# A change to a kernel

A Trainium2 kernel in raw Bass. Each change is traced through the code before it is run; then its result is given, and at the end why.

## The inputs

From the reference program:

~~~python
D_MODEL = 2048
BATCH = 1
SEQ = 256
DEPTH = 1
CHUNK = 64
N_MEM = 256
MIX_WIDTH = D_MODEL
W_A = MIX_WIDTH // 2
G_A = 8
GA_DIM = W_A // G_A
SGU_BLOCK = 128
W_B = MIX_WIDTH - W_A
H_B = 8
DH_B = W_B // H_B
Q_BLOCK = 128
X_HEADS = 4
X_DH = D_MODEL // X_HEADS
D_FF = 5632
EPS = 1e-6
kernel_name = "hybrid_sgu_stickbreak_macaron_block"
_drawn_inputs = setup_inputs
def setup_inputs(seed: int = 0) -> dict:
    key = jax.random.key(seed)
    ks = jax.random.split(key, 32)
    f32 = jnp.float32
    def w(k, shape, fan_in):
        return jax.random.normal(k, shape, f32) * (fan_in ** -0.5)
    def gain(k, shape):
        return 1.0 + 0.05 * jax.random.normal(k, shape, f32)
    L = DEPTH
    return {
        "x": jax.random.normal(ks[0], (BATCH, SEQ, D_MODEL), f32),
        "mem": jax.random.normal(ks[1], (BATCH, N_MEM, D_MODEL), f32),
        "ffn1_norm": gain(ks[2], (L, D_MODEL)),
        "ffn1_w_in": w(ks[3], (L, D_MODEL, 2 * D_FF), D_MODEL),
        "ffn1_w_out": w(ks[4], (L, D_FF, D_MODEL), D_FF),
        "mix_norm": gain(ks[5], (L, D_MODEL)),
        "w_mix_in": w(ks[6], (L, D_MODEL, 2 * W_A + 3 * W_B), D_MODEL),
        "ln_v_gain": gain(ks[7], (L, W_A)),
        "ln_v_bias": 0.02 * jax.random.normal(ks[8], (L, W_A), f32),
        "spatial_w": w(ks[9], (L, G_A, SGU_BLOCK, SGU_BLOCK), SGU_BLOCK),
        "spatial_b": 1.0 + 0.1 * jax.random.normal(ks[10], (L, G_A, SGU_BLOCK), f32),
        "gnorm_a": gain(ks[11], (L, W_A)),
        "gnorm_b": gain(ks[12], (L, W_B)),
        "w_mix_out": w(ks[13], (L, MIX_WIDTH, D_MODEL), MIX_WIDTH),
        "cross_norm": gain(ks[14], (L, D_MODEL)),
        "mem_norm": gain(ks[15], (L, D_MODEL)),
        "w_cq": w(ks[16], (L, D_MODEL, D_MODEL), D_MODEL),
        "w_ckv": w(ks[17], (L, D_MODEL, 2 * D_MODEL), D_MODEL),
        "w_co": w(ks[18], (L, D_MODEL, D_MODEL), D_MODEL),
        "ffn2_norm": gain(ks[19], (L, D_MODEL)),
        "ffn2_w_in": w(ks[20], (L, D_MODEL, 2 * D_FF), D_MODEL),
        "ffn2_w_out": w(ks[21], (L, D_FF, D_MODEL), D_FF),
        "final_norm": gain(ks[22], (D_MODEL,)),
    }
def setup_inputs(seed=0):
    import zlib
    import numpy as np
    out = dict(_drawn_inputs(seed))
    spreads = {}
    factors = {'ln_v_gain': 3.582,
     'ln_v_bias': 8.0,
     'cross_norm': 8.0,
     'mem_norm': 8.0,
     'ffn2_norm': 4.025}
    for name, (base, spread) in spreads.items():
        noise = np.random.default_rng([zlib.crc32(name.encode()), seed]).standard_normal(out[name].shape)
        drawn = base * np.exp(spread * noise) if base else spread * noise
        out[name] = __import__('jax').numpy.asarray(drawn.astype(out[name].dtype))
    for name, factor in factors.items():
        out[name] = (out[name] * factor).astype(out[name].dtype)
    return out
~~~

## The kernel

This version passes the check below. Parts that the changes do not touch are left out, as marked.

~~~python
from contextlib import ExitStack
import concourse.bass as bass
from concourse import mybir
from concourse.alu_op_type import AluOpType as ALU
P = 128
D = 2048
TOK = 256
FF = 5632
W_GROUP = 1024
HEADS_B = 8
EPS = 1e-6
CH = 512
NT = TOK // P
UK = 2
RING = 4
DC = D // CH
KT = D // P
U8 = KT // UK
# ... lines 19 to 23 left out
PAIR = 2 * U8
FAST = 3
def pair_order():
    plain = [(0, u) for u in range(FAST, U8)] + [(1, u) for u in range(FAST, U8)]
    order = []
    for s in range(FAST):
        order += [("fast", s), ("fast", s)] + plain[:2]
        plain = plain[2:]
    return order + plain
# ... lines 33 to 40 left out
ADDED_AT = 12
# ... lines 42 to 47 left out
OUT_PAIR = 2 * U22
OUT_FAST = 8
OUT_LEAD = 4
def out_order():
    plain = [(0, u) for u in range(OUT_FAST, U22)] + [(1, u) for u in range(OUT_FAST, U22)]
    order, plain = plain[:OUT_LEAD], plain[OUT_LEAD:]
    for s in range(OUT_FAST):
        order += [("fast", s), ("fast", s)] + plain[:2]
        plain = plain[2:]
    return order + plain
OUT_ORDER = out_order()
# ... lines 59 to 80 left out
TURNS = [("hid1", FJ), ("h1", DC), ("qk", 4), ("ya0", 1), ("ya1", 1), ("ck0", 1), ("yb0", 1),
# ... lines 82 to 92 left out
GAIN_AT = {}
# ... lines 94 to 96 left out
FIRST_GAIN = GAIN_AT["ffn1_norm"]
STAGED = [("qk", 4), ("ck", DC), ("cq", DC)]
RESIDUAL = [("x", 1), ("h1", DC), ("h2", DC), ("h3", DC), ("out", DC)]
# ... lines 100 to 114 left out
FIRST_PAIR = ([(side, u) for u in range(5) for side in range(2)] + [(0, u) for u in range(5, U8)]
# ... lines 116 to 125 left out
def slot_loads(base, slot):
    n, at = 0, 0
    while at < base:
        length = U8
        for out_base in (FFN1_OUT, FFN2_OUT):
            if out_base <= at < out_base + DC * U22:
                length = OUT_PAIR
        n += len(range(slot, length, RING))
        at += length
    return n
def encoder_block(nc, x, x_cols, mem, mem_cols, first_cols, ws_cols, ffn1_w_in, ffn1_w_out, w_mix_in,
# ... lines 137 to 143 left out
    with ctx:
        def sb(name, shape, dt=f32, scope=ctx):
            return scope.enter_context(nc.sbuf_tensor(name, shape, dt))
        def sem(name):
            return ctx.enter_context(nc.semaphore(name))
# ... lines 149 to 180 left out
        raw = sb("raw", [P, RING, UK, CH])
        w_hi = sb("w_hi", [P, RING, UK, CH], f32r)
        w_lo = sb("w_lo", [P, RING, UK, CH], f32r)
# ... lines 184 to 191 left out
        with ExitStack() as region:
            x_t = sb("x_t", [P, KT, TOK], f32, region)
        with ExitStack() as region:
            mem_t = sb("mem_t", [P, KT, TOK], f32, region)
        with ExitStack() as region:
            hid_hi = sb("hid_hi", [P, FKT - KT, TOK], f32r, region)
            hid_lo = sb("hid_lo", [P, FKT - KT, TOK], f32r, region)
        with ExitStack() as region:
            sb("early_hid_hi", [P, FKT - KT - 4, TOK], f32r, region)
            mix_lo += [sb(f"mix_lo{s}", [P, 3, P], f32r, region) for s in range(1, FAST)]
            sb("gap_hid", [P, 4 * TOK - (FAST - 1) * 3 * P], f32, region)
            sb("early_hid_lo", [P, FKT - KT - 4, TOK], f32r, region)
# ... lines 204 to 209 stand in the diff
            uv = sb("uv", [P, NT, 2 * W_GROUP], f32, region)
            with ExitStack() as inner:
                ws_hi = sb("ws_hi", [P, 8, P], f32r, inner)
                ws_lo = sb("ws_lo", [P, 8, P], f32r, inner)
                gv_hi = sb("gv_hi", [P, NT, CH], f32r, inner)
                gv_lo = sb("gv_lo", [P, NT, CH], f32r, inner)
            with ExitStack() as inner:
# ... lines 217 to 223 left out
                with ExitStack() as late:
                    sp_hi = sb("sp_hi", [P, 2, 384], f32r, late)
# ... lines 226 to 258 left out
        out_t_lo = {"hid1": [out_t_lo_part[:, i] for i in range(3)],
                    "hid2": [b_hi[:, 0:2].rearrange("p k n -> p (k n)"), b_hi[:, 2:4].rearrange("p k n -> p (k n)"),
                             b_lo[:, 0:2].rearrange("p k n -> p (k n)")]}
        out_turn = {"hid1": 0, "hid2": 1}
        def out_count(hid, s):
            return OUT_FAST * out_turn[hid] + s + 1
        w_loaded = [sem(f"w_loaded{r}") for r in range(RING)]
        w_hi_done = sem("w_hi_done")
        w_lo_done = sem("w_lo_done")
        w_used = sem("w_used")
        minus_hi = sem("minus_hi")
        lo_added = sem("lo_added")
        t_full = sem("t_full")
        sent = sem("sent")
        fetched = sem("fetched")
        turned = sem("turned")
        t_hi = sem("t_hi")
        t_read = sem("t_read")
        aux_full = sem("aux_full")
        aux_read = sem("aux_read")
        o_hi = sem("o_hi")
# ... lines 280 to 379 left out
        block = ctx.enter_context(nc.Block())
        def rate(u, length):
            return len(range(u % RING, length, RING))
# ... lines 383 to 386 left out
        def fast_done(base):
            return base + PAIR * (FJ - 1) + FAST_END
        late_pairs = FJ - 1 - DC
        def added_count(base, j):
            return (late_pairs if fast_pairs[base] else 0) - DC + j
        def loads_of(base, j, p):
            return 16 * (slot_loads(base, p % RING) + p // RING + rate(p, PAIR) * j) + 16
        @block.sync
        def _(eng):
            def load(w, index, first, u, wait=True):
                if wait:
                    eng.wait_ge(w_lo_done, first + (u - RING + 1))
                elif u < HALVED:
                    eng.dma_start(raw[:, u, 0], w[u, :, 0:CH]).then_inc(first_w_in[u], 16)
                    eng.dma_start(raw[:, u, 1], w[u, :, CH:2 * CH]).then_inc(w_loaded[u], 16)
                    return
                eng.dma_start(raw[:, u % RING].rearrange("p k n -> p (k n)"),
                              w[bass.ds(index, 1)].rearrange("a p n -> p (a n)")
                              ).then_inc(w_loaded[u % RING], 16)
# ... lines 406 to 417 left out
            def chunk(w, index, base, late=None, early=None, first=False, last=None,
                      before=None):
                for u in range(U8):
                    for turn, at in ((late, 0), (early, 2)):
# ... lines 422 to 440 left out
            def ffn_in(w, base, hid, late=None, last=None):
                if base == FFN1_IN:
                    for p in range(2 * U8):
                        if p and p in X_AT:
                            load_x_t(X_AT.index(p))
                        load(w, p, base, p, wait=p >= RING)
# ... lines 447 to 451 left out
                else:
                    chunk(w, 0, base, late=late, last=last)
                    chunk(w, U8, base + U8, before=last)
                for turned_here, pairs in ((True, (1, DC + 1)), (False, (DC + 1, FJ))):
                    with eng.Fori(*pairs) as j:
                        for p in range(PAIR):
# ... lines 458 to 461 left out
                            load(w, PAIR * j + p, base + PAIR * j, p)
# ... lines 463 to 469 left out
            def ffn_out(w, base, hid, in_base, name):
                for u in range(U22):
                    if u == RING:
                        eng.wait_ge(w_used, fast_done(in_base))
                    if RING <= u < RING + DC:
                        h_again(in_base, u - RING)
# ... lines 476 to 480 left out
                for u in range(U22):
                    if name is not None and u == U8:
                        send(number(TURNS, name), stage[:], res_done, number(RESIDUAL, name) + 1)
                    if name is not None and u == U8 + 2:
                        fetch(number(TURNS, name))
                    load(w, U22 + u, base, U22 + u)
                for p in range(OUT_PAIR):
                    if name is not None and p == OUT_SEND_AT:
                        send(number(TURNS, name, 1), stage[:], res_done, number(RESIDUAL, name, 1) + 1)
                    if name is not None and p == OUT_FETCH_AT:
# ... lines 491 to 494 left out
            for c in range(10):
                late = None
                if c == 0:
                    late = (number(TURNS, "h1", 2), stage[:], res_done, number(RESIDUAL, "h1", 2) + 1)
                if 6 <= c <= 9:
                    late = (number(TURNS, "qk", c - 6), stage[:], staged, number(STAGED, "qk", c - 6) + 1)
                if c == 6:
                    eng.wait_ge(sq_done, number(SQUARES, "mem", DC - 1) + 1)
                chunk(w_mix_in, U8 * c, MIX_IN + U8 * c, late=late,
# ... lines 504 to 509 left out
            for c in range(2 * DC):
                late = early = None
                if c <= 1:
                    early = (number(TURNS, f"ya{c}"), uv[:, :, CH * c:CH * c + CH], ya_done, 3)
                if c >= DC + 2:
                    k = c - DC - 2
                    late = keys(k)
                    early = (number(TURNS, f"yb{k}"), vb[:, :, CH * k:CH * k + CH], yb_done, 5)
                chunk(w_ckv, U8 * c, CKV + U8 * c, late=late, early=early)
            for c in range(DC):
                chunk(w_mix_out, U8 * c, MIX_OUT + U8 * c, late=from_h("h2", c - 2) if c >= 2 else keys(2 + c))
            for c in range(DC):
                chunk(w_cq, U8 * c, CQ + U8 * c,
                      late=from_h("h2", DC - 2) if c == 0 else queries(c - 2) if c >= 2 else None)
# ... lines 524 to 533 left out
            ffn_in(ffn2_w_in, FFN2_IN, "hid2", late=from_h("h3", DC - 2), last=from_h("h3", DC - 1))
# ... lines 535 to 544 left out
        @block.gpsimd
        def _(eng):
# ... lines 547 to 576 left out
                for t in range(NT):
                    last = eng.tensor_tensor(v[:, t], v[:, t], row_gain[:, 1, cols], ALU.add)
                last.then_inc(v_affine, 1)
            def load_mem(q):
                if q:
                    eng.wait_ge(sq_done, number(SQUARES, "mem", q - 1) + 1)
                eng.dma_start(memq[:], mem[0, :, q * CH:(q + 1) * CH].rearrange("(t p) n -> p t n", p=P)
                              ).then_inc(mem_in, 16)
# ... lines 585 to 592 stand in the diff
            eng.wait_ge(out_t_used, out_count("hid1", OUT_FAST - 1))
            eng.dma_start(row_gain[:, 0], ln_v_gain[0:1, :].broadcast_to([P, W_GROUP])
                          ).then_inc(ln_in, 16)
            eng.dma_start(row_gain[:, 1], ln_v_bias[0:1, :].broadcast_to([P, W_GROUP])
                          ).then_inc(ln_in, 16)
            rstd_of("h1", NT)
            eng.wait_ge(w_used, MIX_IN)
# ... lines 600 to 632 left out
                eng.wait_ge(out_stat, t + 1)
                eng.tensor_tensor(rstd[:, k, 0:1], tot[:, k, 0:1], minus_half[:, 0:1], ALU.pow
                                  ).then_inc(out_rstd, 1)
        @block.scalar
        def _(eng):
            steps = [0]
            def chain(ins):
# ... lines 640 to 650 stand in the diff
                if gain is None:
                    eng.activation(dst, src, ACT.Copy).then_inc(t_hi, 1)
                    return
                for i in range(4):
                    last = eng.activation(dst[:, i], src[:, i], ACT.Copy,
                                          scale=gains[:, bass.ds(gain + i, 1)])
                last.then_inc(t_hi, 1)
            def x_hi(u):
                eng.wait_ge(x_t_in[u], 16)
                for k in range(UK * u, UK * u + UK):
                    last = eng.activation(a_hi[:, k], x_t[:, k], ACT.Copy,
                                          scale=gains[:, GAIN_AT["ffn1_norm"] + k:
                                                      GAIN_AT["ffn1_norm"] + k + 1])
                last.then_inc(t_hi, 1)
            def mem_part_hi(q):
                eng.wait_ge(mem_t_in[q], 16)
                for k in range(4 * q, 4 * q + 4):
                    last = eng.activation(b_hi[:, k], mem_t[:, k], ACT.Copy,
                                          scale=gains[:, GAIN_AT["mem_norm"] + k:
                                                      GAIN_AT["mem_norm"] + k + 1])
                last.then_inc(mem_hi, 1)
            def squares(name, n, src):
                if name != "x" or n > 0:
                    eng.wait_ge(sq_done, number(SQUARES, name) + n)
                for t in range(NT):
# ... lines 676 to 678 left out
                    eng.activation(junk[:], src[:, t], ACT.Square, scale=OUT_SCALE if name == "out" else 1.0,
# ... lines 680 to 684 left out
            def to_stage(first, acc_at, rs, free, count):
                eng.wait_ge(w_used, first + U8)
                eng.wait_ge(free, count)
                for t in range(NT):
                    last = eng.activation(stage[:, t], acc[:, NT * acc_at + t], ACT.Copy,
                                          scale=rstd[:, stat(rs), t:t + 1])
                last.then_inc(staged, 1)
            def mix_parts_hi(base, s, hi, used):
                eng.wait_ge(mix_ready, FAST * (fast_pairs[base] > 0) + s + 1)
                eng.activation(mix_hi[s][:], stage4[:, 2:4].rearrange("p a (b n) -> p (a b) n", b=2)[:, 0:3],
                               ACT.Copy)
                eng.wait_ge(w_used, base + used)
                eng.activation(hi[:, UK * s, P:TOK], stage4[:, 3, P:TOK], ACT.Copy).then_inc(mix_hi_done, 1)
            def ffn_in(base, rs, first, hid, first_hi):
                def silu(gate_used):
# ... lines 700 to 702 left out
                    for t in range(NT):
                        last = eng.activation(stage[:, t], acc[:, t], ACT.Silu,
                                              scale=rstd[:, stat(rs), t:t + 1])
                    last.then_inc(silu_done, 1)
                def fast_hi(j, s):
                    p = FAST_AT[s]
                    eng.wait_ge(t1_done, fast_count(base, j, s) + 1)
                    split(base, j, p, PAIR)
                    split(base, j, p + 1, PAIR)
                    eng.wait_ge(t_summed, fast_count(base, j, s) + 1)
                    if s:
                        eng.wait_ge(t_used, fast_count(base, j, s))
                    eng.activation(t_hi_part[:], t_raw[:], ACT.Copy).then_inc(t_hi_done, 1)
                def pair(j, hid_dst):
                    for s in range(FAST):
                        fast_hi(j, s)
# ... lines 719 to 728 stand in the diff
                    split(base, j, PAIR - 2, PAIR)
                    eng.wait_ge(gate_added, fast_pairs[base] + j)
                    for t in range(NT):
                        last = eng.activation(stage[:, t], stage[:, t], ACT.Silu,
                                              scale=rstd[:, stat(rs), t:t + 1])
                    last.then_inc(silu_done, 1)
                    split(base, j, PAIR - 1, PAIR)
                    if hid_dst is not None:
                        fill_hi(turned, number(TURNS, hid) + j, hid_dst, src=turned_hid)
# ... lines 738 to 742 left out
            def ffn_out(base, hid, name, x_hi_of, h_hi, gain):
                for u in range(U22):
                    split(base, 0, u, OUT_PAIR)
# ... lines 746 to 749 left out
                for u in range(U22):
                    split(base, 0, U22 + u, OUT_PAIR)
# ... lines 752 to 754 left out
                    if u == U8 + 1 and h_hi is not None:
                        fill_hi(turned, number(TURNS, name) + 1, h_hi[:, 0:4], gain)
                    if u - 1 in OUT_MIX_AT:
# ... lines 758 to 760 left out
                        eng.activation(out_mix(mix_to[0], s), parts[:, 0:3], ACT.Copy)
                        eng.wait_ge(w_used, base + U22 + s + 1)
                        eng.activation(x_hi_of[:, UK * s, P:TOK], parts[:, 3], ACT.Copy).then_inc(out_mix_hi_done, 1)
                for p in range(OUT_PAIR):
                    if p in OUT_FAST_AT:
                        s = OUT_FAST_AT.index(p)
                        eng.wait_ge(out_t1_done, out_count(hid, s))
                        split(base + 2 * U22, 0, p, OUT_PAIR)
                        split(base + 2 * U22, 0, p + 1, OUT_PAIR)
# ... lines 770 to 772 left out
                        eng.activation(out_t_hi[:], out_t_raw[:], ACT.Copy).then_inc(out_t_hi_done, 1)
                    elif p - 1 not in OUT_FAST_AT:
                        split(base + 2 * U22, 0, p, OUT_PAIR)
# ... lines 776 to 778 left out
                    if p == OUT_TURN_AT + 1 and h_hi is not None:
                        eng.wait_ge(out_t_used, out_count(hid, 2))
                        fill_hi(turned, number(TURNS, name, 1) + 1, h_hi[:, 4:8], gain + 4, src=stage4)
                    if p == OUT_FAST_END + 2:
                        eng.wait_ge(out_t_used, out_count(hid, OUT_FAST - 1))
                        eng.activation(copy_p1, sum_p1, ACT.Copy).then_inc(out_p1_copied, 1)
# ... lines 785 to 791 left out
            eng.activation(nmax[:, 0:1], ones[:, 0:1], ACT.Copy).then_inc(act_self, 1)
            steps[0] += 1
            eng.activation(first_exp[:], ones[:, 0:1], ACT.Silu)
            def first_pair_of_x(silu):
                for p in range(2 * U8):
                    if p == 0:
                        eng.wait_ge(first_w_in[0], 16)
                        eng.activation(w_hi[:, 0, 0], raw[:, 0, 0], ACT.Copy).then_inc(first_hi, 1)
                        eng.wait_ge(gains_in, 16)
                        eng.wait_ge(x_t_in[0], 16)
                        eng.activation(a_hi[:, 1], x_t[:, 1], ACT.Copy,
                                       scale=gains[:, FIRST_GAIN + 1:FIRST_GAIN + 2]).then_inc(t_hi, 1)
                        eng.wait_ge(w_loaded[0], 16)
                        eng.activation(w_hi[:, 0, 1], raw[:, 0, 1], ACT.Copy).then_inc(w_hi_done, 1)
# ... lines 806 to 808 left out
                    if p < HALVED:
                        eng.wait_ge(first_w_in[p], 16)
                        eng.activation(w_hi[:, p, 0], raw[:, p, 0], ACT.Copy).then_inc(first_hi, 1)
                        eng.wait_ge(w_loaded[p], 16)
                        eng.activation(w_hi[:, p, 1], raw[:, p, 1], ACT.Copy).then_inc(w_hi_done, 1)
                        continue
                    split(FFN1_IN, p // U8, p % U8, wait=p >= RING)
# ... lines 816 to 826 left out
            def gelu(c, done):
                eng.wait_ge(w_used, done)
                for t in range(NT):
                    last = eng.activation(uv[:, t, MIX_COLS[c]:MIX_COLS[c] + CH], acc[:, NT * (c % 2) + t],
                                          ACT.Gelu_apprx_tanh, scale=rstd[:, stat("h1"), t:t + 1])
                last.then_inc(gelu_done, 1)
            for c in range(10):
                first = MIX_IN + U8 * c
                for u in range(U8):
                    split(MIX_IN, c, u)
# ... lines 837 to 841 left out
                    if u == 0 and c == 4:
                        eng.wait_ge(ws_done, 1)
                        eng.activation(ws_hi[:], ws_t[:], ACT.Copy).then_inc(ws_hi_done, 1)
                    if u == 4 and 4 <= c <= 5:
# ... lines 846 to 850 left out
                        eng.activation(gv_hi[:], uv[:, :, at:at + CH], ACT.Copy).then_inc(gv_hi_done, 1)
# ... lines 852 to 871 left out
            for c in range(2 * DC):
                first = CKV + U8 * c
                for u in range(U8):
                    split(CKV, c, u)
                    if u == 2 and c == 0:
                        eng.activation(first_exp[:], ones[:, 0:1], ACT.Exp)
                    if u == 0 and c == 0:
                        eng.activation(tri_r[:], tri[:], ACT.Copy).then_inc(sums_ready, 1)
                        eng.activation(ones_r[:], ones[:], ACT.Copy).then_inc(sums_ready, 1)
# ... lines 881 to 893 left out
                    if u == 5 and c < 4:
                        eng.wait_ge(z_done, c + 1)
                        chain(eng.activation(sp[:], z[:], ACT.Abs))
                        chain(eng.activation(sp[:], sp[:], ACT.Exp, scale=-1.0))
                        eng.activation(sp[:], sp[:], ACT.Ln, bias=ones[:, 0:1]).then_inc(log_done, 1)
                    if u == 6 and c < 4:
                        eng.wait_ge(sp_masked, c + 1)
                        eng.activation(sp_hi[:], sp[:], ACT.Copy).then_inc(sp_hi_done, 1)
# ... lines 902 to 907 left out
            for c in range(DC):
                for u in range(U8):
                    split(MIX_OUT, c, u)
# ... lines 911 to 916 left out
            def exponentials(head):
                eng.wait_ge(nmax_done, head + 1)
                for t in range(NT):
                    last = eng.activation(prob[:, t], aux4[:, t], ACT.Exp, bias=nmax[:, t:t + 1],
                                          scale=float(CH) ** -0.5, accum_out=esum[:, t:t + 1])
                last.then_inc(prob_exp, 1)
            def keys_hi(head):
                eng.wait_ge(w_used, CQ)
                eng.wait_ge(turned, number(TURNS, f"ck{head}") + 1)
                eng.activation(k_hi(head), mem_k[:, 4 * head:4 * head + 4], ACT.Copy).then_inc(k_hi_done, 1)
            def values_hi(head):
                eng.wait_ge(w_used, CQ)
                eng.wait_ge(val_done, number(VALUES, "cv", head) + 1)
                eng.activation(v_hi(head), mem_v[:, :, CH * head:CH * head + CH], ACT.Copy
# ... lines 931 to 935 left out
            def prob_t_hi(head):
                eng.wait_ge(aux_full, AUX.index(f"pt{head}") + 1)
                eng.activation(p_hi[:], aux4[:, 2:4], ACT.Copy).then_inc(p_hi_done, 1)
            def head_out_hi(head):
                eng.wait_ge(aux_full, AUX.index(f"o{head}") + 1)
                eng.activation(a_hi[:, 4 * head:4 * head + 4], aux4, ACT.Copy).then_inc(o_hi, 1)
            for c in range(DC):
                for u in range(U8):
                    split(CQ, c, u)
# ... lines 945 to 971 left out
            for u in range(2 * U8):
                split(CO, 0, u)
# ... lines 974 to 991 left out
            for c in range(2, DC):
                for u in range(U8):
                    split(CO, c, u)
# ... lines 995 to 1000 left out
            def first_pair_of_h3(silu):
                for p in range(2 * U8):
                    split(FFN2_IN, p // U8, p % U8)
# ... lines 1004 to 1017 left out
            def last_square(t, count, cols):
# ... lines 1019 to 1021 left out
                eng.activation(junk[:, cols], h[:, t, slice(D - CH + cols.start, D - CH + cols.stop)],
                               ACT.Square, scale=OUT_SCALE, accum_out=out_sq[:, t, DC:DC + 1]
# ... lines 1024 to 1026 left out
            for n in range(DC):
# ... lines 1028 to 1030 left out
                eng.activation(h[:, 0, n * CH:(n + 1) * CH], src, ACT.Copy,
                               scale=rstd[:, stat("out0"), 0:1]).then_inc(out_act, 1)
# ... lines 1033 to 1035 left out
            chain(eng.activation(h[:, 1, cols], h[:, 1, cols], ACT.Copy, scale=rstd[:, stat("out1"), 0:1]))
            eng.dma_start(out[0, P:2 * P, cols], h[:, 1, cols]).then_inc(out_stored, 16)
        @block.vector
        def _(eng):
# ... lines 1040 to 1044 left out
            def split(u, count, units=1):
                eng.wait_ge(w_hi_done, count + 1)
                eng.tensor_tensor(w_lo[:, u % RING], raw[:, u % RING], w_hi[:, u % RING].bitcast(f32),
                                  ALU.subtract).then_inc(w_lo_done, units)
            def fill_lo(split_fill, dst, hi, gain=None, src=tp[:]):
                eng.wait_ge(t_hi, split_fill + 1)
                if gain is None:
# ... lines 1052 to 1081 left out
            def residual(done, acc_at, n, scale=1.0):
                eng.wait_ge(w_used, done)
                cols = h[:, :, bass.ds(CH * n, CH)]
                eng.scalar_tensor_tensor(out=cols, in0=acc[:, bass.ds(NT * acc_at, NT), :], scalar=scale,
# ... lines 1086 to 1114 left out
            def ffn_in(base, rs, first, hid, first_hi, first_lo):
                def up_drained(j):
                    eng.wait_ge(gate_read, silus[base] + 1 + j)
                    eng.wait_ge(w_used, base + PAIR + PAIR * j)
# ... lines 1119 to 1152 left out
                def pair(j, hi, lo):
# ... lines 1154 to 1171 left out
                    eng.wait_ge(w_used, base + PAIR * j + GATE_END)
# ... lines 1173 to 1187 left out
                eng.sem_inc(gate_read, 1)
# ... lines 1189 to 1193 left out
            def ffn_out(base, hidden, hid, name, hi, lo, gain):
# ... lines 1195 to 1225 left out
                def chunk_residual(n):
                    eng.wait_ge(w_used, base + U22 * (n + 1))
                    eng.wait_ge(sent, 16 * number(TURNS, hid, FJ - 1) + (16 * n + 16 if hi is not None else 16))
# ... lines 1229 to 1256 left out
                def sums_of_weights(s):
# ... lines 1258 to 1260 left out
                    for at in (p, p + 1):
                        eng.wait_ge(w_loaded[at % RING], 16 * (slot_loads(first, at % RING) + at // RING + 1))
# ... lines 1263 to 1330 left out
            eng.sem_inc(res_done, 1)
            def first_pair_of_x():
                for p in range(2 * U8):
                    if p == 0:
                        eng.tensor_scalar(a_hi[:, 0], first_x, gains[:, FIRST_GAIN:FIRST_GAIN + 1], None, ALU.mult
                                          ).then_inc(first_x_hi, 1)
                        for k, src, ready in ((0, first_x, first_x_hi), (1, x_t[:, 1], t_hi)):
# ... lines 1338 to 1342 left out
                            eng.wait_ge((first_hi, w_hi_done)[k], 1)
# ... lines 1344 to 1348 left out
                    if p < HALVED:
# ... lines 1350 to 1352 left out
                        eng.wait_ge(w_hi_done, p + 1)
                        eng.tensor_tensor(w_lo[:, p, 1], raw[:, p, 1], w_hi[:, p, 1].bitcast(f32),
                                          ALU.subtract).then_inc(w_lo_done, 1)
                        continue
                    split(p, p)
# ... lines 1358 to 1392 left out
            def gate_half(half):
# ... lines 1394 to 1402 left out
                eng.sem_inc(ya_done, 1)
                eng.sem_inc(aux_read, 1)
            for c in range(10):
                first = MIX_IN + U8 * c
                for u in range(U8):
                    split(u, first + u)
# ... lines 1409 to 1468 left out
            for c in range(2 * DC):
                first = CKV + U8 * c
                for u in range(U8):
                    if u == 6 and c < 4:
                        masked_softplus(c)
                    split(u, first + u)
# ... lines 1475 to 1478 left out
                    if u == 1 and 1 <= c <= 4:
# ... lines 1480 to 1486 left out
                        eng.sem_inc(ex_done, 1)
                        eng.sem_inc(aux_read, 1)
# ... lines 1489 to 1501 left out
                    if u == 3 and 1 <= c <= 4:
# ... lines 1503 to 1508 left out
                        eng.sem_inc(yb_done, 1)
                        eng.sem_inc(aux_read, 1)
# ... lines 1511 to 1516 left out
                    if u == 5 and c < 4:
                        eng.wait_ge(aux_full, AUX.index(f"z{c}") + 1)
                        chain(eng.tensor_scalar(z[:], aux[:, :, 0:384], P ** -0.5, None, ALU.mult))
                        eng.sem_inc(z_done, 1)
                        eng.sem_inc(aux_read, 1)
# ... lines 1522 to 1530 left out
            for c in range(DC):
                first = MIX_OUT + U8 * c
                for u in range(U8):
                    split(u, first + u)
# ... lines 1535 to 1546 left out
            def normalise(head):
# ... lines 1548 to 1552 left out
                eng.sem_inc(prob_done, 1)
                eng.sem_inc(aux_read, 1)
# ... lines 1555 to 1578 left out
            for c in range(DC):
                first = CQ + U8 * c
                for u in range(U8):
                    split(u, first + u)
# ... lines 1583 to 1614 left out
            for u in range(2 * U8):
                split(u, CO + u)
# ... lines 1617 to 1630 left out
            for c in range(2, DC):
                for u in range(U8):
                    split(u, CO + U8 * c + u)
# ... lines 1634 to 1640 left out
            def first_pair_of_h3():
                for p in range(2 * U8):
                    split(p % U8, FFN2_IN + p)
# ... lines 1644 to 1699 left out
        @block.tensor
        def _(eng):
            def products(unit, slot, k_of, acc_at, start, stop):
                eng.wait_ge(w_lo_done, unit + 1)
                for i in range(UK):
                    x_hi, x_lo = k_of(i)
                    for t in range(NT):
                        dst = acc[:, bass.ds(NT * acc_at + t, 1), :]
                        rows = slice(t * P, (t + 1) * P)
                        eng.matmul(dst, x_hi[:, rows], w_hi[:, slot, i], start=start and i == 0,
                                   stop=False)
                        eng.matmul(dst, x_hi[:, rows], w_lo[:, slot, i], start=False, stop=False)
                        last = eng.matmul(dst, x_lo[:, rows], w_hi[:, slot, i], start=False,
                                          stop=stop and i == UK - 1)
                last.then_inc(w_used, 1)
            def unit_d(first, u, hi, lo, acc_at):
                products(first + u, u % RING,
# ... lines 1717 to 1722 left out
            def ffn_in(base, hi, lo, first):
# ... lines 1724 to 1730 left out
                def ring_block(p, i):
                    return w_hi[:, p % RING, i], w_lo[:, p % RING, i]
                def sum_block(i):
                    return t_hi_part[:, i], t_lo_part[:, i]
                def fast(j, s):
                    p = FAST_AT[s]
                    unit = base + PAIR * j + p
# ... lines 1738 to 1740 left out
                    three(sum_p1, block_of(UK * s, 0), ring_block(p, 1), start, stop)
                    three(sum_p5, s1, ring_block(p, 0), start, stop).then_inc(w_used, 1)
                    eng.wait_ge(t_lo_done, fast_count(base, j, s) + 1)
                    three(sum_p7, s3, sum_block(0), start, stop)
                    three(sum_p6, s2, sum_block(1), start, stop)
                    three(acc[:, 1], block_of(UK * s + 1, 1), sum_block(2), start, False).then_inc(t_used, 1)
                    eng.wait_ge(w_lo_done, unit + 2)
                    three(acc[:, 0], block_of(UK * s + 1, 0), ring_block(p + 1, 0), start, False)
# ... lines 1749 to 1756 stand in the diff
                        eng.wait_ge(w_lo_done, base + PAIR * j + p + 1)
# ... lines 1758 to 1765 stand in the diff
                eng.wait_ge(silu_done, silus[base] + 1)
                eng.wait_ge(mix_lo_done, FAST * (fast_pairs[base] > 0) + FAST)
# ... lines 1768 to 1778 stand in the diff
                def unit(n, u, acc_at):
                    products(base + U22 * n + u, (U22 * n + u) % RING, lambda i: k_tile(UK * u + i), acc_at,
                             u == 0, u == U22 - 1)
                eng.wait_ge(gate_read, silus[in_base] + FJ)
                for u in range(U22):
                    if u == 0 or UK * u % 4 == 0 and UK * u // 4 in LATE_CHUNKS:
                        eng.wait_ge(t_read, number(FILLS, hid, UK * u // 4 if u else DC - 1) + 1)
# ... lines 1786 to 1798 left out
                def ring_block(p, i):
                    return w_hi[:, p % RING, i], w_lo[:, p % RING, i]
                def sum_block(i):
                    return out_t_hi[:, i], out_t_lo[hid][i]
                def fast(s):
# ... lines 1804 to 1812 left out
                    three(sum_p1, block_of(UK * s, 0), ring_block(p, 1), start, stop)
                    three(sum_p5, s1, ring_block(p, 0), start, stop).then_inc(w_used, 1)
                    eng.wait_ge(w_lo_done, first + p + 2)
                    three(acc[:, 0], block_of(UK * s + 1, 0), ring_block(p + 1, 0), False, stop)
                    if s == 0:
                        eng.wait_ge(res_done, number(RESIDUAL, name, 1) + 1)
                    three(acc[:, NT], block_of(UK * s, 1), ring_block(p + 1, 1), start, False).then_inc(w_used, 1)
# ... lines 1820 to 1823 left out
                def plain(p):
                    side, u = OUT_ORDER[p]
                    eng.wait_ge(w_lo_done, first + p + 1)
                    for i in range(UK):
                        for t in range(NT):
                            start = i == 0 and (p == 0 or p == OUT_UP_START and t == 1)
                            stop = side == 1 and u == U22 - 1 and i == UK - 1
                            last = three(acc[:, NT * side + t], block_of(UK * u + i, t), ring_block(p, i), start, stop)
                    last.then_inc(w_used, 1)
                eng.wait_ge(res_done, number(RESIDUAL, name, 0) + 1)
                for p in range(OUT_PAIR - (RING if name == "out" else 0)):
                    if p in OUT_FAST_AT:
                        fast(OUT_FAST_AT.index(p))
                    elif OUT_ORDER[p][0] != "fast":
                        plain(p)
# ... lines 1839 to 1841 left out
                for t in range(NT):
                    rows = slice(t * P, (t + 1) * P)
                    dst = acc[:, NT * (n % 2) + t]
                    def last_products(tiles, cols, to, start=False, stop=False):
                        for k in tiles:
# ... lines 1847 to 1851 left out
                            eng.matmul(to, x_hi[:, rows], w_hi[:, p % RING, i, cols],
                                       start=start and k == tiles[0], stop=False)
                            eng.matmul(to, x_hi[:, rows], w_lo[:, p % RING, i, cols], start=False,
                                       stop=False)
                            last = eng.matmul(to, x_lo[:, rows], w_hi[:, p % RING, i, cols], start=False,
                                              stop=stop and k == tiles[-1])
                        return last
                    if t < NT - 1:
                        last_products(range(FKT - RING * UK, FKT), slice(0, CH), dst, stop=True
# ... lines 1861 to 1863 left out
                    last_products(range(FKT - RING * UK, FKT - LAST_HALVED), slice(0, CH), dst)
# ... lines 1865 to 1877 left out
            def by_part(p, tiles, x_hi_in, w_hi_in, x_lo_in, w_lo_in):
                side, u = FIRST_PAIR[p]
                def part(x, w, start=False):
                    for k in tiles:
                        for t in range(NT):
                            last = eng.matmul(acc[:, NT * side + t], x[:, k, t * P:(t + 1) * P],
                                              w[:, p % RING, k - UK * u], start=start and k == 0, stop=False)
# ... lines 1885 to 1887 left out
                part(a_hi, w_hi, start=True)
                eng.wait_ge(*x_lo_in)
                part(a_lo, w_hi)
                eng.wait_ge(*w_lo_in)
                return part(a_hi, w_lo)
            def first_pair_of_x():
                by_part(0, [0], (first_x_hi, 1), (first_hi, 1), (first_lo, 1), (first_lo, 2))
                by_part(0, [1], (t_hi, 1), (w_hi_done, 1), (t_read, 1), (w_lo_done, 1)).then_inc(w_used, 1)
                for p in range(1, 2 * U8):
                    side, u = FIRST_PAIR[p]
                    if p < HALVED:
                        x_hi_in, x_lo_in = (t_hi, u + 1), (t_read, u + 1)
                        by_part(p, [UK * u], x_hi_in, (first_hi, 1 + p), x_lo_in, (first_lo, 2 + p))
                        by_part(p, [UK * u + 1], x_hi_in, (w_hi_done, p + 1), x_lo_in, (w_lo_done, p + 1)
                                ).then_inc(w_used, 1)
                        continue
                    if p < 6:
                        by_part(p, [UK * u, UK * u + 1], (t_hi, u + 1), (w_hi_done, p + 1), (t_read, u + 1),
# ... lines 1906 to 1908 left out
                    products(FFN1_IN + p, p % RING,
                             lambda i: (a_hi[:, UK * u + i], a_lo[:, UK * u + i]), side, False, u == U8 - 1)
            ffn_in(FFN1_IN, a_hi, a_lo, first_pair_of_x)
            ffn_out(FFN1_OUT, FFN1_IN, b_hi, b_lo, "hid1", "h1")
            def head_pair(base, hi, lo, name):
                for pos, (c, u) in enumerate(HEAD_PAIR):
# ... lines 1915 to 1918 left out
                    products(base + pos, pos % RING, lambda i: (hi[:, UK * u + i], lo[:, UK * u + i]), c,
# ... lines 1920 to 2058 left out
            for pos, (c, u) in enumerate(CO_PAIR):
# ... lines 2060 to 2063 left out
                products(CO + pos, pos % RING,
# ... lines 2065 to 2079 left out
def lay_out(inputs):
# ... lines 2081 to 2101 left out
    def pairs():
        places = []
        for j in range(1, FJ):
            sides = [CH * j, FF + CH * j]
            for p, (side, u) in enumerate(PAIR_ORDER):
                if side != "fast":
                    places.append((sides[side], u))
# ... lines 2109 to 2113 left out
    def out_chunks():
        places = chunks(out_cols[:2], U22)
        for p, (side, u) in enumerate(OUT_ORDER):
            if side != "fast":
                places.append((out_cols[2 + side], u))
# ... lines 2119 to 2123 left out
    def chunks(cols, length=U8):
        return [(col, u) for col in cols for u in range(length)]
    in_cols = [side + CH * j for j in range(FJ) for side in (0, FF)]
# ... lines 2127 to 2129 left out
    arrays = {
# ... lines 2131 to 2134 left out
        "ffn1_w_in": units("ffn1_w_in", [(in_cols[side], u) for side, u in FIRST_PAIR] + pairs()),
# ... lines 2136 to 2161 left out
~~~

## The check

Each version is built for the chip and then run in the instruction-level simulator with its race detector on. The run must end, and the outputs must be finite and agree with the reference within bounds. A version can fail by a data race, a semaphore race, a deadlock, NaN or inf, wrong values, a read of memory that it has not written, or a refusal by the build. The simulator fills memory that was never written with NaN and refuses most reads of bytes that still belong to an earlier tile.

## Change 1, to the kernel above

~~~diff
--- before.py
+++ after.py
@@ -204,6 +204,7 @@
             shared = sb("shared", [P, NT, CH], f32, region)
         with ExitStack() as region:
             sb("hid_of_four", [P, 16, TOK], f32r, region)
+            added_hi = sb("added_hi", [P, UK, CH], f32r, region)
             added_lo = sb("added_lo", [P, UK, CH], f32r, region)
         with ExitStack() as region:
             qk_t = sb("qk_t", [P, 2 * HEADS_B, TOK], f32, region)
@@ -585,8 +586,7 @@
             def lo_parts_added(w, base):
                 for j in range(DC + 1, FJ):
                     eng.wait_ge(minus_hi, added_count(base, j))
-                    eng.dma_start(added_lo[:].rearrange("p k n -> p (k n)"),
-                                  w[PAIR * j + ADDED_AT],
+                    eng.dma_start(added_lo[:].rearrange("p k n -> p (k n)"), w[PAIR * j + ADDED_AT],
                                   accum_op=ALU.add).then_inc(lo_added, 16)
             rstd_of("x", NT)
             lo_parts_added(ffn1_w_in, FFN1_IN)
@@ -640,11 +640,16 @@
                 steps[0] += 1
                 ins.then_inc(act_self, 1)
                 eng.wait_ge(act_self, steps[0])
-            def split(base, n, u, length=U8, wait=True):
+            def split(base, n, u, length=U8, wait=True, added=False):
                 loads = slot_loads(base, u % RING) + u // RING + rate(u, length) * n
                 eng.wait_ge(w_loaded[u % RING], 16 * loads + 16)
                 if wait:
                     eng.wait_ge(w_used, base + length * n + (u - RING + 1))
+                if added:
+                    eng.activation(added_hi[:], raw[:, u % RING], ACT.Copy)
+                    eng.activation(added_lo[:], raw[:, u % RING], ACT.Copy, scale=-1.0).then_inc(minus_hi, 1)
+                    eng.sem_inc(w_hi_done, 1)
+                    return
                 eng.activation(w_hi[:, u % RING], raw[:, u % RING], ACT.Copy).then_inc(w_hi_done, 1)
             def fill_hi(ready, count, dst, gain=None, src=tp[:]):
                 eng.wait_ge(ready, count)
@@ -719,10 +724,7 @@
                         split(base, j, FAST_AT[s] + 2, PAIR)
                         split(base, j, FAST_AT[s] + 3, PAIR)
                     for p in range(4 * FAST, PAIR - 3):
-                        split(base, j, p, PAIR)
-                        if p == ADDED_AT and hid_dst is None:
-                            eng.activation(added_lo[:], raw[:, p % RING], ACT.Copy, scale=-1.0
-                                           ).then_inc(minus_hi, 1)
+                        split(base, j, p, PAIR, added=p == ADDED_AT and hid_dst is None)
                     eng.wait_ge(w_used, base + PAIR * j + FAST_END)
                     eng.activation(copy_p1, sum_p1, ACT.Copy).then_inc(p1_copied, 1)
                     split(base, j, PAIR - 3, PAIR)
@@ -1749,8 +1751,9 @@
                     if s == 0:
                         eng.wait_ge(up_read, silus[base] + j)
                     three(acc[:, NT], block_of(UK * s, 1), ring_block(p + 1, 1), start, False).then_inc(w_used, 1)
-                def plain(j, p, added):
+                def plain(j, p, late):
                     side, u = PAIR_ORDER[p]
+                    added = late and p == ADDED_AT
                     if added:
                         eng.wait_ge(lo_added, 16 * added_count(base, j))
                     else:
@@ -1758,8 +1761,8 @@
                     for i in range(UK):
                         for t in range(NT):
                             start = p == UP_START and i == 0 and t == 1
-                            stop = u == U8 - 1 and i == UK - 1
-                            block = (w_hi[:, p % RING, i], added_lo[:, i]) if added else ring_block(p, i)
+                            stop = (p == ADDED_AT if late and side else u == U8 - 1) and i == UK - 1
+                            block = (added_hi[:, i], added_lo[:, i]) if added else ring_block(p, i)
                             last = three(acc[:, NT * side + t], block_of(UK * u + i, t), block, start, stop)
                     last.then_inc(w_used, 1)
                 first()
@@ -1768,11 +1771,12 @@
                 for late, pairs in ((False, (1, DC + 1)), (True, (DC + 1, FJ))):
                     with eng.Fori(*pairs) as j:
                         eng.wait_ge(gate_read, silus[base] + j)
-                        for p in range(PAIR):
+                        taken = [p for p in range(PAIR) if p != ADDED_AT] + [ADDED_AT]
+                        for p in taken if late else range(PAIR):
                             if p in FAST_AT:
                                 fast(j, FAST_AT.index(p))
                             elif PAIR_ORDER[p][0] != "fast":
-                                plain(j, p, late and p == ADDED_AT)
+                                plain(j, p, late)
             def ffn_out(base, in_base, hi, lo, hid, name):
                 def k_tile(k):
                     return (hi[:, k], lo[:, k]) if k < KT else (hid_hi[:, k - KT], hid_lo[:, k - KT])
~~~

### Trace

1. The hunks in order.
 - SBUF: `added_hi` `[P, 2, 512]` f32r is placed between `hid_of_four` and `added_lo`.
 - gpsimd: a DMA call is re-wrapped, with no change of meaning.
 - scalar `split`: a path `added=True` writes `added_hi` and `added_lo` from `raw`, increments `minus_hi`, then runs `eng.sem_inc(w_hi_done, 1)`. `w_hi` is not written.
 - scalar `pair`: the unit at `ADDED_AT` uses that path in late pairs.
 - tensor `plain`: new `late` flag, `stop` condition and `added_hi` operand.
 - tensor loop: in late pairs the unit `ADDED_AT` is taken last.

2. Constants. `KT` = 16, `U8` = 8, `PAIR` = 16, `FAST` = 3, `RING` = 4. `pair_order` gives p 0,1 fast; 2,3 = (0,3),(0,4); 4,5 fast; 6,7 = (0,5),(0,6); 8,9 fast; 10 = (0,7); 11 = (1,3); 12 to 15 = (1,4) to (1,7). So `ADDED_AT` = 12 is an up unit in slot 0. `FJ` = 5632/512 = 11 and the late pairs are j = 5 to 10.

3. Placement. `hid_of_four` takes 16*256*4 = 16384 bytes, `added_hi` takes 16384 to 20480, and `added_lo` moves to 20480 to 24576. In the overlapping region `early_hid_hi` has (44-16-4) = 24 tiles, which is 24576 bytes, and `mix_lo1` follows it. The new pair ends exactly where `mix_lo1` begins. Of `hid_hi`, this covers the tiles of chunks 8 and 9. Do the fills of those tiles meet the last reads? ACT's `split` in `ffn_out` at u = 3 waits for `w_used` at the full input count, which now includes unit 12 of pair 10. The fill lines are left out; nothing printed puts a fill ahead of that wait.

4. Accumulation. The late order is 0..11, 13, 14, 15, 12. Gate units have side 0, so `stop` stays at u = 7, p = 10. For side 1, `stop` falls at p = 12, i = 1, the last product. Starts at p = 11 or in the fast units are untouched. The sum receives the same terms. The early loop has `late` False and keeps its old behaviour.

5. Do `w_used` counts still protect the slots? After p = 11 the count is 12, after 13 it is 13, after 14 it is 14, after 15 it is 15, and after 12 it is 16. ACT's split of p = 15 waits for 12, so slot 3's unit 11 is done. The next pair's p = 0 waits for 16j + 16 - 3 = 16j + 13; slot 0 was last read by unit 8, since 12 no longer uses `w_hi`. Next p = 1 waits for 16j + 14; unit 13 is done at count 13. Next p = 2 waits for count 15; unit 14 is done at 14. Next p = 3 waits for 16; unit 15 is done. No slot is freed early. Can it hang? Each wait needs only units whose inputs were split before it: count 13 needs unit 13, while ACT waits for it only at the next pair. Unit 12 needs `lo_added`, whose DMA depends on `minus_hi` alone. No cycle appears. The gate wait at `GATE_END` precedes unit 12, and the up drain waits for the complete pair.

6. `added_hi` from writer to reader. ACT writes `added_hi`, then `added_lo` with `minus_hi`. ScalarE is strict FIFO, the gpsimd DMA waits for `minus_hi`, and tensor waits for `lo_added`. The read is ordered. The next write, at j + 1, waits for `w_used` at 16(j+1) + 9, above the 16(j+1) that unit 12 completes. Both operands are f32r in SBUF and pass as `w_hi` did. The negated Copy still cancels the rounded high part.

7. The new `w_hi_done` increment. Previously unit 12's count came from its activation:
 `eng.activation(w_hi[:, u % RING], raw[:, u % RING], ACT.Copy).then_inc(w_hi_done, 1)`.
 Now it comes from `eng.sem_inc(w_hi_done, 1)` with no `chain` ahead. Is it tied to the completion of earlier ACT work? The Trainium skill's PSUM page states that semaphore ops run on the sequencer, which waits for prior instructions only to be dispatched, so such an increment is no completion signal. Elsewhere the kernel treats it accordingly: the printed `z_done` and `aux_read` increments follow a `chain(...)` that waits on its own semaphore.

8. Run at j = 5, with B = the `w_hi_done` count at the start of this pair. ACT issues split(10), which brings B + 11; split(11), B + 12; then the two added activations; then the bare increment. Waits between split(11) and that increment are `w_loaded[0]` for unit 12 and `w_used >= base + 16j + 9`. The first concerns a DMA; the second is met when unit 8 has been multiplied. Neither depends on split(11)'s activation finishing. Four activations may be dispatched and unfinished, within the 8-deep queue. The bare increment can land after split(10) but before split(11) completes, making B + 12.

9. Who waits for B + 12? Vector's `split` has `eng.wait_ge(w_hi_done, count + 1)` and reads `w_hi[:, u % RING]`. Its late-pair calls are left out, but unit 11 is an ordinary unit whose low part tensor reads through `ring_block(11, i)`, so some wait must cover its high part at that count. That wait can then be met by either the activation or the bare increment, and `w_hi` slot 3 may be read unfinished. Does unit 13's split close it? It adds a later count, B + 14, and protects only waits at that level.

10. The raw slot. Sync reloads slot 0 after `w_lo_done` covers unit 12. How vector counts unit 12 is left out. If it is counted together with unit 13, the B + 14 completion covers both raw reads; if it rests on B + 13 alone, the bare increment leaves `raw[:, 0]` exposed too. This is secondary.

11. Weighing. Space, accumulation order, slot reuse and `added_hi` ordering hold. The one weak place is `w_hi_done`: an unchained sequencer increment joins completion increments of unfinished activations on one counted semaphore, in every late pair. Numbers could still be right on a benign schedule, but a race detector looks at ordering. The forecast is a semaphore race; the remaining doubt is whether the simulator holds the bare increment behind the earlier activations.

Verdict before the run: it fails with a semaphore race (chance of passing: 35 in 100).

### Result

The version failed with a semaphore race.

~~~text
SemaphoreRace: Activation (I-2460) increments semaphore 104:w_hi_done from 92 to 93 and is not ordered after DVE (I-5052)'s wait for it >= 90, which can be met by Activation (I-2434) (incremented it to 90) and also by this update: on hardware the wait may pass after either.
~~~

## Trying a fix

Steps 7 to 9 found it. With B likely 80, I-2460 is the bare `sem_inc` making 93 for unit 12; I-5052 awaits 90, unit 9's high part, from I-2434. Completion of the `added_hi` copy must carry the increment, as the `w_hi` copy did.

~~~diff
--- before.py
+++ after.py
@@ -647,7 +647,6 @@
                     eng.wait_ge(w_used, base + length * n + (u - RING + 1))
                 if added:
-                    eng.activation(added_hi[:], raw[:, u % RING], ACT.Copy)
+                    eng.activation(added_hi[:], raw[:, u % RING], ACT.Copy).then_inc(w_hi_done, 1)
                     eng.activation(added_lo[:], raw[:, u % RING], ACT.Copy, scale=-1.0).then_inc(minus_hi, 1)
-                    eng.sem_inc(w_hi_done, 1)
                     return
                 eng.activation(w_hi[:, u % RING], raw[:, u % RING], ACT.Copy).then_inc(w_hi_done, 1)
~~~

Completion of the `added_hi` copy now follows the earlier ScalarE increments, so 93 cannot precede 90. Each unit still adds one, and the negated copy still follows that increment, as in the passing kernel. The raw slot is likely released after unit 13's copy. Tensor still waits for `lo_added`. A remaining risk is a fault hidden by the first, chiefly in the enlarged placement over chunks 8 and 9, whose fills are left out. Chance of passing: 87 in 100.

The patched version passed the check.

The run confirms that tying unit 12's count to the `added_hi` copy cures the fault; the patched version was not run on a chip. It keeps the late order and the new operand, gives up no part of the change and adds no wait. The forecast's raw slot release rests on left-out vector lines; the pass agrees. The word "must" in the try was too strong: a bare increment issued after a wait for the earlier activations would be ordered too.

## Why change 1 failed

The deciding rule is in the Trainium skill's page on PSUM: an increment attached to an engine instruction fires on its completion, while a sequencer increment waits only for dispatch. Before the change, the `w_hi` activation carried unit 12's count, so strict FIFO kept it behind the earlier splits.

On a chip. A chip could be harmed too (not run): DVE could subtract an unfinished `w_hi`. The message agrees.

The trace in hindsight. The forecast was right for the right cause. Steps 7 and 8 decided it. Steps 8 and 9 took the wait for B + 12 as their example, while the message names B + 10, two units earlier; the mechanism is the same. Step 9 rested on left-out vector calls; the message confirms that DVE waits on this semaphore in that pair, though at the lower count. Step 10 rested on left-out counting for `raw` slot 0. The runs rule out release on B + 13 alone: in the patched version unit 12's count comes from the first of its two reads of `raw`, as in the kernel before the change, so that count alone does not cover the second read, and both passed. The closing doubt, whether the simulator holds the bare increment behind earlier activations, is settled: it treats it as unordered. The patched version leaves the new placement and the late order unchanged, and it passed with them.

To carry over. When a change replaces an increment attached to an engine instruction by a standalone `sem_inc` on a counted semaphore, check, for each wait on a lower count, that the new increment is ordered after that wait or after the increments that the wait counted. A completion increment on a later instruction of the same in-order engine gives the second order, and so does a wait for the engine's own earlier incrementing instructions before the `sem_inc`. With neither order the count can run ahead of the work for waits on earlier units too.
